# A change to a kernel

A Trainium2 kernel in raw Bass. Each change is traced through the code before it is run; then its result is given, and at the end why.

## The inputs

From the reference program:

~~~python
D_MODEL = 1024
BATCH = 1
SEQ = 256
DEPTH = 1
N_BRANCH = 4
BRANCH_W = D_MODEL // 4
POOL_WINDOWS = (2, 4, 8, 16)
POOL_GROUPS = len(POOL_WINDOWS)
POOL_GW = BRANCH_W // POOL_GROUPS
SG_HEADS = 4
SG_CHUNK = 128
SG_HD = BRANCH_W // SG_HEADS
CONV_WIDTH = 31
ATT_HEADS = 4
ATT_HD = BRANCH_W // ATT_HEADS
ATT_BLOCK = 128
COL_SIZES = (
    BRANCH_W,
    2 * BRANCH_W,
    2 * BRANCH_W,
    BRANCH_W,
    BRANCH_W,
    BRANCH_W,
    ATT_HEADS,
    N_BRANCH * D_MODEL,
)
COL_TOTAL = int(sum(COL_SIZES))
COL_SPLITS = tuple(int(i) for i in np.cumsum(COL_SIZES)[:-1])
N_EXPERTS = 64
TOP_K = 6
N_GROUPS = 8
TOPK_GROUPS = 4
EXPERT_FF = 256
SHARED_FF = 256
ROUTE_SCALE = 2.5
MOE_CHUNK = 128
EPS = 1e-6
N_MOD = 6
kernel_name = "hybrid_pool_sgmlp_conformer_fox_moe_adaln"
_drawn_inputs = setup_inputs
def setup_inputs(seed: int = 0) -> dict:
    key = jax.random.key(seed)
    ks = jax.random.split(key, 32)
    f32 = jnp.float32
    n = lambda i, shape: jax.random.normal(ks[i], shape, dtype=f32)
    L, D, E = DEPTH, D_MODEL, N_EXPERTS
    return {
        "x": n(0, (BATCH, SEQ, D)),
        "c": n(1, (BATCH, D)),
        "w_in": n(2, (L, D, COL_TOTAL)) * D ** -0.5,
        "b_f": 3.0 + 0.5 * n(3, (L, ATT_HEADS)),
        "pool_w": n(4, (L, POOL_GROUPS, POOL_GW, POOL_GW)) * POOL_GW ** -0.5,
        "pool_scale": 1.0 + 0.1 * n(5, (L, BRANCH_W)),
        "sg_ln_g": 1.0 + 0.1 * n(6, (L, BRANCH_W)),
        "sg_ln_b": 0.02 * n(7, (L, BRANCH_W)),
        "sg_w": n(8, (L, SG_HEADS, SG_CHUNK, SG_CHUNK)) * (0.5 * SG_CHUNK ** -0.5),
        "sg_b": 1.0 + 0.1 * n(9, (L, SG_HEADS, SG_CHUNK)),
        "conv_w": n(10, (L, CONV_WIDTH, BRANCH_W)) * CONV_WIDTH ** -0.5,
        "conv_b": 0.02 * n(11, (L, BRANCH_W)),
        "conv_ln_g": 1.0 + 0.1 * n(12, (L, BRANCH_W)),
        "conv_ln_b": 0.02 * n(13, (L, BRANCH_W)),
        "w_branch": n(14, (L, N_BRANCH, BRANCH_W, D)) * BRANCH_W ** -0.5,
        "w_out": n(15, (L, D, D)) * D ** -0.5,
        "mix_norm_g": 1.0 + 0.1 * n(16, (L, D)),
        "ffn_norm_g": 1.0 + 0.1 * n(17, (L, D)),
        "ada_w": n(18, (L, D, N_MOD * D)) * (0.5 * D ** -0.5),
        "ada_b": 0.02 * n(19, (L, N_MOD * D)),
        "router_w": n(20, (L, D, E)) * D ** -0.5,
        "router_bias": 0.01 * n(21, (L, E)),
        "exp_w1": n(22, (L, E, D, EXPERT_FF)) * D ** -0.5,
        "exp_w3": n(23, (L, E, D, EXPERT_FF)) * D ** -0.5,
        "exp_w2": n(24, (L, E, EXPERT_FF, D)) * EXPERT_FF ** -0.5,
        "shared_w1": n(25, (L, D, SHARED_FF)) * D ** -0.5,
        "shared_w3": n(26, (L, D, SHARED_FF)) * D ** -0.5,
        "shared_w2": n(27, (L, SHARED_FF, D)) * SHARED_FF ** -0.5,
        "final_norm_g": 1.0 + 0.1 * n(28, (D,)),
    }
def setup_inputs(seed=0):
    import zlib
    import numpy as np
    out = dict(_drawn_inputs(seed))
    spreads = {}
    factors = {'sg_ln_g': 3.095, 'sg_ln_b': 26.535, 'conv_b': 3.527, 'conv_ln_b': 3.761}
    for name, (base, spread) in spreads.items():
        noise = np.random.default_rng([zlib.crc32(name.encode()), seed]).standard_normal(out[name].shape)
        drawn = base * np.exp(spread * noise) if base else spread * noise
        out[name] = __import__('jax').numpy.asarray(drawn.astype(out[name].dtype))
    for name, factor in factors.items():
        out[name] = (out[name] * factor).astype(out[name].dtype)
    return out
~~~

## The kernel

This version passes the check below. Parts that the changes do not touch are left out, as marked.

~~~python
from contextlib import ExitStack
import concourse.bass as bass
from concourse import mybir
F32 = mybir.dt.float32
I32 = mybir.dt.int32
BF16 = mybir.dt.bfloat16
ALU = mybir.AluOpType
ACT = mybir.ActivationFunctionType
AX = mybir.AxisListType.X
P = 128
D = 1024
T = 256
TB = T // P
KD = D // P
BW = 256
NB = 4
# ... lines 17 to 19 left out
E = 64
# ... lines 21 to 24 left out
FF = 256
CAP = 64
PAIRS = E // 2
MAX_PASS = T // CAP
EPS = 1e-6
NEG = -1e30
COL = {"pool": 0, "sg_u": 256, "sg_v": 512, "conv_a": 768, "conv_g": 1024, "q": 1280, "k": 1536,
       "v": 1792, "f": 2048, "gate": 2052}
# ... lines 33 to 38 stand in the diff
LAG = 3
N_GATE = 16
def unit_plan():
    units = [("ada", i) for i in range(8)] + [("mix", i) for i in range(8)]
    for g in range(N_GATE):
# ... lines 44 to 57 stand in the diff
    C_W += _w
C_EARLY = C_AT["upper"]
# ... lines 60 to 66 left out
M_AT, M_W = {}, 0
# ... lines 68 to 71 left out
def decoder_layer(nc, a, out):
    with ExitStack() as ctx:
        def sb(name, shape, dt=F32):
            return ctx.enter_context(nc.sbuf_tensor(name, shape, dt))
        def sem(name):
            return ctx.enter_context(nc.semaphore(name))
        def carver(region, size):
            at = [0]
            def carve(*shape, parts=P):
# ... lines 81 to 88 left out
                names = "abcd"[:len(shape)]
                pattern = "p (" + " ".join(names) + ") -> p " + " ".join(names)
# ... lines 91 to 99 stand in the diff
        r_bias = sb("r_bias", [P, E])
        crep = sb("crep", [P, KD, 32])
        csig = sb("csig", [P, KD])
        cact = sb("cact", [P, KD])
        ada_b = sb("ada_b", [P, 256])
        part2 = sb("part2", [P, 2, 512])
# ... lines 106 to 118 left out
        n_pass = sb("n_pass", [P, 1], I32)
# ... lines 120 to 140 left out
        reg3 = sb("reg3", [P, 2 * D])
# ... lines 142 to 145 left out
        reg4 = sb("reg4", [P, 2 * D])
# ... lines 147 to 155 left out
        c6 = carver(reg6, W6)
        y = c6(NB, 2, T)
        gb = c6(2 * T)
# ... lines 159 to 169 left out
        c6 = carver(reg6, W6)
        c6(NB * 2 * T + 2 * T)
        take = c6(TB * P).bitcast(BF16).rearrange("p (b t s) -> p b t s", b=2, t=TB)
        xg = c6(2, KD, P)
        turned = c6(2, 2, P)
        give = c6(TB * P).bitcast(BF16).rearrange("p (b t s) -> p b t s", b=2, t=TB)
# ... lines 176 to 183 stand in the diff
        sg1, th, hid = c5(FF), c5(FF), c5(FF)
        y_rest.append(c5(512))
        c6 = carver(reg6, NB * 2 * T)
        score, sel, gt = c6(TB, E), c6(TB, E), c6(TB, E)
# ... lines 188 to 201 stand in the diff
        B_OUT = [0, 1, 2, 3]
        B_GATH, B_HID, B_Y = 4, 5, [6, 7]
        landed = [sem(f"landed{s}") for s in range(SLOTS)]
        w13_landed = [sem(f"w13_landed{r}") for r in range(RING_PAIRS)]
        w2_landed = [sem(f"w2_landed{r}") for r in range(RING_PAIRS)]
        w13_used = [sem(f"w13_used{r}") for r in range(RING_PAIRS)]
        w2_used = [sem(f"w2_used{r}") for r in range(RING_PAIRS)]
        names = """x_in const_in par_in ada_b_in misc_in late_in v_step a_step p_step
# ... lines 210 to 212 left out
            sgw_done sg_done sg_y pooled_done pool_mm pool_y zero_done
            csum_done conv_c cvar_done conv_var conv_rstd conv_n conv_sig conv_y
# ... lines 215 to 221 stand in the diff
        unit_read = [sem(f"unit_read{b}") for b in range(2)]
        def cn(name, lo=0, hi=None):
            at = C_AT[name]
            return const[:, at + lo:at + (CONST[name] if hi is None else hi)]
# ... lines 226 to 228 left out
        ident = cn("ident")
        def unit(u):
            return ring[:, SLOT[u], :]
        def linker(eng, s):
            count = [0]
            def link(ins):
                count[0] += 1
                ins.then_inc(s, 1)
                eng.wait_ge(s, count[0])
            return link
        def source(u):
            kind, i = u
            if kind == "ada":
                return a["ada_w"][0, :, i * 256:(i + 1) * 256].rearrange("(p k) n -> p k n", k=KD)
            if kind in ("mix", "gate"):
                c = COL[MIX[i]] if kind == "mix" else COL["gate"] + (i % 4) * D + (i // 4) * 256
                return a["w_in"][0, :, c:c + 256].rearrange("(p k) n -> p k n", k=KD)
            if kind == "branch":
# ... lines 247 to 259 stand in the diff
        @block.sync
        def _(sp):
            sp.dma_start(x_sb[:, :, :], a["x"][0].rearrange("(b p) d -> p b d", p=P)).then_inc(S["x_in"], 16)
            for u in UNITS:
                if u in BEFORE:
                    sp.wait_ge(*used_up(BEFORE[u]))
                src = source(u)
                dst = unit(u)
# ... lines 268 to 293 stand in the diff
                sp.dma_start(out[0, tb * P:(tb + 1) * P, hf * 512:(hf + 1) * 512],
                             h2[:, tb, hf * 512:(hf + 1) * 512]).then_inc(S["stored"], 16)
            sp.wait_ge(S["stored"], 64)
        @block.gpsimd
# ... lines 298 to 304 stand in the diff
            link(pool.memset(glu[:, :, 0:PAD], 0.0))
# ... lines 306 to 313 left out
            pool.wait_ge(S["xT_done"], 2 * KD)
# ... lines 315 to 320 stand in the diff
                .then_inc(S["final_in"], 16)
            pool.wait_ge(S["h2T_done"], 4)
            for i in range(2):
                pool.wait_ge(S["part_done"], i + 1)
                pool.tensor_tensor(h2, h2, parts[i], ALU.subtract).then_inc(S["rest_done"], 1)
        @block.scalar
        def _(act):
            link = linker(act, S["a_step"])
            act.dma_start(par[:, :], a["par"]).then_inc(S["par_in"], 16)
            act.dma_start(const[:, 0:C_EARLY], a["const"][:, 0:C_EARLY]).then_inc(S["const_in"], 16)
            act.dma_start(ada_b[:, :], a["ada_bp"]).then_inc(S["ada_b_in"], 16)
            act.wait_ge(S["par_in"], 16)
            act.activation(csig[:, :], pr("c"), ACT.Sigmoid).then_inc(S["c_sig"], 1)
# ... lines 334 to 336 left out
            act.activation(ssq[:, 2:4], ssq[:, 0:2], ACT.Copy, scale=1.0 / D).then_inc(S["x_sq"], 1)
# ... lines 338 to 419 left out
            for g in range(N_GATE):
# ... lines 421 to 423 left out
                act.activation(sig[:, g % (LAG + 2), :], ub(g)[:, :], ACT.Sigmoid).then_inc(unit_read[g % 2], 1)
                if g % 2 == 0 and g:
                    cast_out(g // 2 - 1)
                if g % 2:
# ... lines 428 to 431 left out
                    act.activation(part2[:, m % 2, :], bank[B_ADA][:, :], ACT.Copy).then_inc(S["part2_done"], 1)
                if g == CONV_AT:
# ... lines 434 to 436 left out
                    act.activation(sq_c[:, :, :], conv[:, :, :], ACT.Sigmoid).then_inc(S["conv_sig"], 1)
            cast_out(7)
            for tb in range(TB):
                for k in (2 * tb, 2 * tb + 1):
                    cols = slice((k % 2) * 512, (k % 2 + 1) * 512)
# ... lines 442 to 452 left out
            def h_part(i):
                act.activation(parts[i], h2, ACT.Copy).then_inc(S["part_done"], 1)
            h_part(0)
            act.wait_ge(S["sc_mm"], 1)
            act.activation(score[:, :, :].rearrange("p b e -> p (b e)"), bank[4][:, 0:TB * E], ACT.Sigmoid)\
# ... lines 458 to 504 stand in the diff
                    act.wait_ge(S["x3_done"], k + 1)
                    act.activation(junk[:, cols], x_sb[:, tb, cols], ACT.Square, accum_out=ssq[:, k:k + 1])\
# ... lines 507 to 510 left out
        def _(dve):
# ... lines 512 to 531 left out
            dve.wait_ge(S["misc_in"], 32)
            for h in range(HEADS):
                dve.tensor_tensor(sgw[:, h, :], sgw[:, h, :], cn("upper"), ALU.mult).then_inc(S["sgw_done"], 1)
# ... lines 535 to 568 left out
                dve.tensor_tensor(logit[:, h % 2, :], bank[4 + h][:, 0:384], cn("mask"), ALU.add)\
# ... lines 570 to 674 left out
            for tb in range(TB):
                for k in (2 * tb, 2 * tb + 1):
                    cols = slice((k % 2) * 512, (k % 2 + 1) * 512)
                    dve.wait_ge(S["out_mm"], k + 1)
# ... lines 679 to 683 left out
                    dve.tensor_tensor(x_sb[:, tb, cols], x_sb[:, tb, cols], gb[:, :], ALU.add).then_inc(S["x2_done"], 1)
# ... lines 685 to 693 left out
            def pick(vals, n, k, m_gt, m_eq, m_pre):
# ... lines 695 to 700 left out
                link(dve.tensor_scalar(need[:, :], need[:, :], -1.0, float(k), ALU.mult, ALU.add))
                for tb in range(TB):
                    link(dve.tensor_tensor_scan(m_pre[:, tb, :], cn("ones", 0, n), m_eq[:, tb, :], 0.0, ALU.mult, ALU.add))
# ... lines 704 to 709 stand in the diff
                for g in range(GROUPS):
# ... lines 711 to 715 left out
            link(dve.tensor_tensor(sel[:, :, :].rearrange("p b (g i) -> p (b g) i", g=GROUPS),
                                   sel[:, :, :].rearrange("p b (g i) -> p (b g) i", g=GROUPS),
                                   gt_g[:, :, :].rearrange("p b g -> p (b g)").unsqueeze(2).to_broadcast([P, TB * GROUPS, 8]),
# ... lines 719 to 797 stand in the diff
                    cols = slice((k % 2) * 512, (k % 2 + 1) * 512)
# ... lines 799 to 804 left out
                    dve.tensor_tensor(x_sb[:, tb, cols], x_sb[:, tb, cols], gb[:, :], ALU.add).then_inc(S["x3_done"], 1)
# ... lines 806 to 810 left out
                for hf in range(2):
                    cols = slice(hf * 512, (hf + 1) * 512)
                    dve.scalar_tensor_tensor(out=h2[:, tb, cols], in0=x_sb[:, tb, cols], scalar=rstd[:, 10 + tb:11 + tb],
                                             in1=final_g[:, cols], op0=ALU.mult, op1=ALU.mult).then_inc(S["fin_done"], 1)
        @block.tensor
        def _(pe):
            def mm(o, lhsT, rhs, start=True, stop=True):
                return pe.matmul(o, lhsT, rhs, start=start, stop=stop, skip_group_check=True)
            def ready(u):
                pe.wait_ge(landed[SLOT[u]], 16 * (FILLS[u] + 1))
            pe.wait_ge(S["const_in"], 16)
            def ada(i, b):
# ... lines 823 to 825 left out
                cols = slice((i % 2) * 256, (i % 2 + 1) * 256)
# ... lines 827 to 830 left out
                mm(bank[b][0:32, cols], sel_row, ada_b[:, :], start=False, stop=True).then_inc(S["ada_done"], 1)
# ... lines 832 to 835 left out
            for tb in range(TB):
                pe.wait_ge(S["xn_done"], tb + 1)
                for k in range(KD):
                    pe.transpose(bank[4 + k // 2][:, (k % 2) * T + tb * P:(k % 2) * T + (tb + 1) * P],
                                 xn[:, tb, k::KD],
                                 ident).then_inc(S["xT_done"], 1)
# ... lines 842 to 929 left out
            def branch(g):
# ... lines 931 to 944 left out
                ins.then_inc(S["branch_done"], 1)
# ... lines 946 to 971 left out
            for k in range(4):
                tb, hf = k // 2, k % 2
# ... lines 974 to 978 left out
                for j in range(KD):
                    pe.wait_ge(S["merged_done"], 3 * (j // 2 + 1))
# ... lines 981 to 988 stand in the diff
                for q in range(2):
                    for k in range(4):
                        ins = pe.transpose(bank[OUT_BANK[2 * tb + q]][:, k * P:(k + 1) * P],
                                           h2[:, tb, 4 * q + k::KD], ident)
# ... lines 993 to 995 left out
            for tb in range(TB):
# ... lines 997 to 1046 stand in the diff
                    ins = mm(bank[B_OUT[k]][:, :], give[:, b, tb, :], y_parts[:, i, hf * 512:(hf + 1) * 512],
# ... lines 1048 to 1102 stand in the diff
                scatter(1, k, True).then_inc(S["sum_done"], 1)
def constants():
# ... lines 1105 to 1107 left out
    c["ident"][:] = i == j
# ... lines 1109 to 1123 left out
def lay_out(inp):
    import numpy as np
    cols = [inp["c"][0].reshape(P, KD), inp["mix_norm_g"][0].reshape(P, KD)]
# ... lines 1127 to 1140 left out
    misc = np.concatenate([wf, sg_w, pool_w.reshape(P, -1)] + rows + [sg_bias.reshape(P, -1)], 1)
# ... lines 1142 to 1163 left out
~~~

## The check

Each version is built for the chip and then run in the instruction-level simulator with its race detector on. The run must end, and the outputs must be finite and agree with the reference within bounds. A version can fail by a data race, a semaphore race, a deadlock, NaN or inf, wrong values, a read of memory that it has not written, or a refusal by the build. The simulator fills memory that was never written with NaN and refuses most reads of bytes that still belong to an earlier tile.

## Change 1, to the kernel above

~~~diff
--- before.py
+++ after.py
@@ -33,6 +33,7 @@
 RING_PAIRS = 2
 SLOTS = 6 * RING_PAIRS
 STEPS = PAIRS // RING_PAIRS
+SPLIT = STEPS // 2
 UNIT = 2048
 MIX = ["conv_g", "conv_a", "q", "k", "v", "sg_v", "sg_u", "pool"]
 CONV_AT = 4
@@ -44,14 +45,16 @@
         if g % 4 == 3:
             units.append(("branch", g // 4))
         units += [("gate", g), ("ada", 8 + g)]
-    units += [("out", i) for i in range(4)] + [("sw1", 0), ("sw3", 0), ("sw2", 0)]
+    units += [("out", i) for i in range(4)] + [("sw1", 0), ("sw3", 0)]
     return units
 UNITS = unit_plan()
-SLOT = {u: i % SLOTS for i, u in enumerate(UNITS)}
+SHIFT = -len(UNITS) % SLOTS
+SLOT = {u: (i + SHIFT) % SLOTS for i, u in enumerate(UNITS)}
+LAST = {SLOT[u]: u for u in UNITS}
 BEFORE = {u: UNITS[i - SLOTS] for i, u in enumerate(UNITS) if i >= SLOTS}
 FILLS = {u: i // SLOTS for i, u in enumerate(UNITS)}
 CONST = {"ident": 128, "rows4": 128, "bias_sel": 24 * 32, "upper": 128, "strict": 128, "ones": 256,
-         "mask": 384, "inv": 512, "iota": 64, "thr": 3}
+         "inv": 512, "iota": 64, "thr": 3, "mask": 384}
 C_AT, C_W = {}, 0
 for _n, _w in CONST.items():
     C_AT[_n] = C_W
@@ -91,9 +94,10 @@
                 return flat.rearrange(pattern, **{x: d for x, d in zip(names, shape)})
             return carve
         ring = sb("ring", [P, SLOTS, UNIT])
-        const = sb("const", [P, C_W])
+        const_misc = sb("const_misc", [P, C_W + M_W])
+        const, misc = const_misc[:, 0:C_W], const_misc[:, C_W:C_W + M_W]
+        shared_w2 = const_misc[:, C_W + M_W - UNIT:]
         par = sb("par", [P, P_W])
-        misc = sb("misc", [P, M_W])
         x_sb = sb("x_sb", [P, TB, D])
         hT = sb("hT", [P, KD, T])
         router = sb("router", [P, KD, E])
@@ -176,8 +180,7 @@
         y_parts = c6(3 * D // 2).bitcast(BF16).rearrange("p (i d) -> p i d", i=3)
         y_rest = [c6(512)]
         ident_b = c6(P // 2).bitcast(BF16)
-        EP = E + 4
-        gate_parts = c6(TB * 3 * EP // 2).bitcast(BF16).rearrange("p (t i e) -> p t i e", t=TB, i=3)
+        gate_parts = c6(TB * 3 * E // 2).bitcast(BF16).rearrange("p (t i e) -> p t i e", t=TB, i=3)
         gate_pair = c6(2 * TB * 3).bitcast(BF16).rearrange("p (b t i e) -> p b t i e", b=2, t=TB, i=3)
         slot_gate = c6(2)
         c5 = carver(reg5, W5)
@@ -188,14 +191,13 @@
         eq, pre, picked = c6(TB, E), c6(TB, E), c6(TB, E)
         top = c6(TB, GROUPS, 8)
         gs, gt_g, eq_g, pre_g = (c6(TB, GROUPS) for _ in range(4))
-        pos = c6(TB, EP)
-        gates = c6(TB, EP)
-        gates_rest = c6(TB, EP)
+        pos = c6(TB, E)
+        gates = c6(TB, E)
+        gates_rest = c6(TB, E)
         hid_s = c6(TB, FF)
-        hT_flat = hT[:, :, :].rearrange("p k t -> p (k t)")
         parts = [r.bitcast(BF16).rearrange("p (b d) -> p b d", b=TB)
-                 for r in (reg3[:, 0:D], reg4[:, D:2 * D], hT_flat[:, 0:D])]
-        hidT_s = hT_flat[:, D:D + 2 * T].rearrange("p (b j t) -> p b j t", b=TB, j=2)
+                 for r in (reg3[:, 0:D], reg4[:, D:2 * D], part2[:, :, :].rearrange("p m n -> p (m n)"))]
+        hidT_s = gb.rearrange("p (b j t) -> p b j t", b=TB, j=2)
         bank = [ctx.enter_context(nc.psum_tensor(f"bank{i}", [P, 512], F32)) for i in range(8)]
         B_UNIT = [0, 1]
         B_ADA, B_CAST = 2, 3
@@ -215,7 +217,7 @@
             logits_done logit_done exp_done prob_done pT_done pT_read av_done av_y
             gb_done merged_done branch_done part2_done cast_done cast_read out_mm
             x2_done x2_sq x2_var x2_rstd h2_done h2T_done h2T_read
-            part_done rest_done sc_mm score_done picked_done rank_done npass_done sh_done sh_sig sh_hid sh_T sh_TT
+            part_done rest_done sc_mm score_done picked_done rank_done npass_done sh_done sh_sig sh_hid sh_T sh_TT sw2_in
             take_built pair_gates gate_mm slot_gated gathered gath_read sig1_done th_done hid_done turn_done turn_read
             give_read y0_done y_top y_less_top y_mid y_split pos_next sum_done ident_b_done x3_done x3_sq x3_var x3_rstd fin_done stored""".split()
         S = {n: sem(n) for n in names}
@@ -247,13 +249,12 @@
                 return a["w_branch"][0, :, :, i * 256:(i + 1) * 256].rearrange("n (j p) d -> p (n j) d", p=P)
             if kind == "out":
                 return a["w_out"][0, i * 256:(i + 1) * 256, :].rearrange("(j p) d -> p j d", p=P)
-            if kind == "sw2":
-                return a["shared_w2"][0].rearrange("(p j) d -> p (j d)", j=2)
             return a["shared_" + kind[1:]][0].rearrange("(p k) f -> p (k f)", k=KD)
         def used_up(u):
             kind, i = u
             return {"ada": (S["ada_done"], i + 1), "mix": (S["unit_done"], i + 1), "gate": (S["unit_done"], 9 + i),
-                    "branch": (S["branch_done"], 4 * i + 4), "out": (S["out_mm"], 4)}[kind]
+                    "branch": (S["branch_done"], 4 * i + 4), "out": (S["out_mm"], 4), "sw1": (S["sh_done"], TB),
+                    "sw3": (S["sh_done"], TB)}[kind]
         w13_src = [a[n][0].rearrange("e (p k) f -> e p (k f)", k=KD) for n in ("exp_w1", "exp_w3")]
         w2_src = a["exp_w2"][0].rearrange("e (p j) d -> e p (j d)", j=2)
         block = ctx.enter_context(nc.Block())
@@ -268,26 +269,37 @@
                 if len(src.shape) == 3:
                     dst = dst.rearrange("p (k n) -> p k n", k=src.shape[1])
                 sp.dma_start(dst, src).then_inc(landed[SLOT[u]], 16)
-            def load_pair(r, use, it):
-                first = it * (2 * RING_PAIRS) + 2 * r
-                sp.wait_ge(w13_used[r], use + 1)
+            def load_13(r, e, w, it):
+                sp.dma_start(ring[:, 6 * r + 2 * e + w, :],
+                             w13_src[w][bass.ds(it * (2 * RING_PAIRS) + (2 * r + e), 1)].rearrange("e p n -> (e p) n"))\
+                  .then_inc(w13_landed[r], 16)
+            def load_2(r, e, it):
+                sp.dma_start(ring[:, 6 * r + 4 + e, :],
+                             w2_src[bass.ds(it * (2 * RING_PAIRS) + (2 * r + e), 1)].rearrange("e p n -> (e p) n"))\
+                  .then_inc(w2_landed[r], 16)
+            def load_step(use, it):
+                for r in range(RING_PAIRS):
+                    sp.wait_ge(w13_used[r], use)
+                    for e in range(2):
+                        for w in range(2):
+                            load_13(r, e, w, it)
+                    sp.wait_ge(w2_used[r], use)
+                    for e in range(2):
+                        load_2(r, e, it)
+            for r in range(RING_PAIRS):
                 for e in range(2):
                     for w in range(2):
-                        sp.dma_start(ring[:, 6 * r + 2 * e + w, :],
-                                     w13_src[w][bass.ds(first + e, 1)].rearrange("e p n -> (e p) n"))\
-                          .then_inc(w13_landed[r], 16)
-                sp.wait_ge(w2_used[r], use + 1)
+                        sp.wait_ge(*used_up(LAST[6 * r + 2 * e + w]))
+                        load_13(r, e, w, 0)
                 for e in range(2):
-                    sp.dma_start(ring[:, 6 * r + 4 + e, :],
-                                 w2_src[bass.ds(first + e, 1)].rearrange("e p n -> (e p) n")).then_inc(w2_landed[r], 16)
-            with sp.Fori(0, STEPS - 1) as it:
-                for r in range(RING_PAIRS):
-                    load_pair(r, it, it)
+                    sp.wait_ge(*used_up(LAST[6 * r + 4 + e]))
+                    load_2(r, e, 0)
+            with sp.Fori(1, STEPS - 1) as it:
+                load_step(it, it)
             sp.wait_ge(S["npass_done"], 1)
             passes = sp.value_load(n_pass[0:1, 0:1], min_val=1, max_val=MAX_PASS)
             with sp.Fori(STEPS - 1, passes * STEPS) as use:
-                for r in range(RING_PAIRS):
-                    load_pair(r, use, use % STEPS)
+                load_step(use, use % STEPS)
             for k in range(4):
                 sp.wait_ge(S["fin_done"], k + 1)
                 tb, hf = k // 2, k % 2
@@ -298,7 +310,7 @@
         def _(pool):
             link = linker(pool, S["p_step"])
             pool.wait_ge(S["ada_done"], 4)
-            pool.dma_start(misc[:, :], a["misc"]).then_inc(S["misc_in"], 16)
+            pool.dma_start(misc, a["misc"]).then_inc(S["misc_in"], 16)
             pool.dma_start(const[:, C_EARLY:], a["const"][:, C_EARLY:]).then_inc(S["misc_in"], 16)
             pool.dma_start(router[:, :, :], a["router_w"][0].rearrange("(p k) e -> p k e", k=KD)).then_inc(S["late_in"], 16)
             pool.dma_start(r_bias[:, :], a["router_bias"][0:1, :].partition_broadcast(P)).then_inc(S["late_in"], 16)
@@ -315,6 +327,8 @@
             fill(qa[HD:KA, :, :], 1.0, 5)
             fill(ka[HD:KA, :, :], 1.0, 6)
             pool.wait_ge(S["sg_y"], 1)
+            pool.wait_ge(S["pool_mm"], 1)
+            pool.dma_start(shared_w2, a["shared_w2"][0].rearrange("(p j) d -> p (j d)", j=2)).then_inc(S["sw2_in"], 16)
             pool.dma_start(scale_f, a["ffn_norm_g"][0:1, :].partition_broadcast(P)).then_inc(S["late_in"], 16)
             pool.wait_ge(S["h2_done"], TB)
             pool.dma_start(final_g, a["final_norm_g"].rearrange("(o d) -> o d", o=1).partition_broadcast(P))\
@@ -458,47 +472,51 @@
                .then_inc(S["score_done"], 1)
             act.wait_ge(S["rest_done"], 1)
             h_part(1)
-            for tb in range(TB):
+            def shared_sigmoid(tb):
                 act.wait_ge(S["sh_done"], tb + 1)
                 act.activation(hid_s[:, tb, :], bank[5 + tb][:, 0:FF], ACT.Sigmoid).then_inc(S["sh_sig"], 1)
+            shared_sigmoid(0)
             act.wait_ge(S["rest_done"], 2)
             h_part(2)
+            shared_sigmoid(1)
             for q in range(2):
                 act.wait_ge(S["gathered"], q + 1)
-                act.activation(xg[:, 0, 4 * q:4 * q + 4, :].rearrange("p k s -> p (k s)"), bank[B_GATH][:, :], ACT.Copy)\
-                   .then_inc(S["gath_read"], 1)
+                act.activation(xg[:, 0, 4 * q:4 * q + 4, :].rearrange("p k s -> p (k s)"),
+                               bank[B_GATH if q == 0 else B_Y[1]][:, :], ACT.Copy).then_inc(S["gath_read"], 1)
+            def step(use):
+                for r in range(RING_PAIRS):
+                    n = use * RING_PAIRS + r
+                    nxt = (r + 1) % 2
+                    def copy_gathered(q):
+                        act.wait_ge(S["gathered"], 2 * n + (3 + q))
+                        act.activation(xg[:, nxt, 4 * q:4 * q + 4, :].rearrange("p k s -> p (k s)"),
+                                       bank[B_GATH][:, :], ACT.Copy).then_inc(S["gath_read"], 1)
+                    copy_gathered(0)
+                    act.wait_ge(w13_used[r], use + 1)
+                    act.activation(sg1[:, :], bank[B_HID][:, 0:FF], ACT.Sigmoid).then_inc(S["sig1_done"], 1)
+                    copy_gathered(1)
+                    act.wait_ge(S["turn_done"], n + 1)
+                    act.activation(turned[:, r, :, :].rearrange("p k s -> p (k s)"), bank[B_HID][:, 0:2 * P], ACT.Copy)\
+                       .then_inc(S["turn_read"], 1)
+                    act.activation(give[:, r, :, :].rearrange("p t s -> p (t s)"), bank[B_HID][:, 2 * P:4 * P], ACT.Copy)\
+                       .then_inc(S["give_read"], 1)
+                    act.wait_ge(S["y0_done"], n + 1)
+                    act.activation(y_parts[:, 0, 0:512], bank[B_Y[0]][:, :], ACT.Copy).then_inc(S["y_top"], 1)
+                    act.wait_ge(w2_used[r], use + 1)
+                    act.activation(y_parts[:, 0, 512:D], bank[B_Y[1]][:, :], ACT.Copy).then_inc(S["y_top"], 1)
+                    for hf in range(2):
+                        act.wait_ge(S["y_less_top"], 2 * n + (hf + 1))
+                        act.activation(y_parts[:, 1, hf * 512:(hf + 1) * 512], y_rest[hf], ACT.Copy)\
+                           .then_inc(S["y_mid"], 1)
+            with act.Fori(0, SPLIT) as use:
+                step(use)
             act.wait_ge(S["sh_T"], 1)
-            act.activation(hidT_s[:, :, :, :].rearrange("p b j t -> p (b j t)"), bank[7][:, :], ACT.Copy)\
+            act.activation(hidT_s[:, :, :, :].rearrange("p b j t -> p (b j t)"), bank[B_GATH][:, :], ACT.Copy)\
                .then_inc(S["sh_TT"], 1)
             act.wait_ge(S["npass_done"], 1)
             passes = act.value_load(n_pass[0:1, 0:1], min_val=1, max_val=MAX_PASS)
-            with act.Fori(0, passes) as ps:
-                with act.Fori(0, STEPS) as it:
-                    for r in range(RING_PAIRS):
-                        use = ps * (STEPS) + it
-                        n = use * RING_PAIRS + r
-                        nxt = (r + 1) % 2
-                        def copy_gathered(q):
-                            act.wait_ge(S["gathered"], 2 * n + (3 + q))
-                            act.activation(xg[:, nxt, 4 * q:4 * q + 4, :].rearrange("p k s -> p (k s)"),
-                                           bank[B_GATH][:, :], ACT.Copy).then_inc(S["gath_read"], 1)
-                        copy_gathered(0)
-                        act.wait_ge(w13_used[r], use + 2)
-                        act.activation(sg1[:, :], bank[B_HID][:, 0:FF], ACT.Sigmoid).then_inc(S["sig1_done"], 1)
-                        copy_gathered(1)
-                        act.wait_ge(S["turn_done"], n + 1)
-                        act.activation(turned[:, r, :, :].rearrange("p k s -> p (k s)"), bank[B_HID][:, 0:2 * P], ACT.Copy)\
-                           .then_inc(S["turn_read"], 1)
-                        act.activation(give[:, r, :, :].rearrange("p t s -> p (t s)"), bank[B_HID][:, 2 * P:4 * P], ACT.Copy)\
-                           .then_inc(S["give_read"], 1)
-                        act.wait_ge(S["y0_done"], n + 1)
-                        act.activation(y_parts[:, 0, 0:512], bank[B_Y[0]][:, :], ACT.Copy).then_inc(S["y_top"], 1)
-                        act.wait_ge(w2_used[r], use + 2)
-                        act.activation(y_parts[:, 0, 512:D], bank[B_Y[1]][:, :], ACT.Copy).then_inc(S["y_top"], 1)
-                        for hf in range(2):
-                            act.wait_ge(S["y_less_top"], 2 * n + (hf + 1))
-                            act.activation(y_parts[:, 1, hf * 512:(hf + 1) * 512], y_rest[hf], ACT.Copy)\
-                               .then_inc(S["y_mid"], 1)
+            with act.Fori(SPLIT, passes * STEPS) as use:
+                step(use)
             for tb in range(TB):
                 for k in (2 * tb, 2 * tb + 1):
                     cols = slice((k % 2) * 512, (k % 2 + 1) * 512)
@@ -704,6 +722,9 @@
                 link(dve.tensor_tensor(m_pre, m_pre, need[:, :].unsqueeze(2).to_broadcast([P, TB, n]), ALU.is_le))
                 link(dve.tensor_tensor(m_eq, m_eq, m_pre, ALU.mult))
                 return dve.tensor_tensor(m_gt, m_gt, m_eq, ALU.add)
+            dve.memset(give[:, 1, :, :], 0.0).then_inc(S["give_read"], 1)
+            dve.memset(y_parts[:, :, :], 0.0).then_inc(S["y_split"], 2)
+            dve.tensor_copy(ident_b, ident).then_inc(S["ident_b_done"], 1)
             dve.wait_ge(S["score_done"], 1)
             link(dve.tensor_tensor(sel[:, :, :], score[:, :, :], r_bias[:, :].unsqueeze(1).to_broadcast([P, TB, E]), ALU.add))
             for tb in range(TB):
@@ -719,79 +740,79 @@
                                    ALU.add))
             pick(sel[:, :, :], E, TOPK, picked[:, :, :], eq[:, :, :], pre[:, :, :]).then_inc(S["picked_done"], 1)
             dve.wait_ge(S["picked_done"], 1)
-            dve.tensor_copy(ident_b, ident).then_inc(S["ident_b_done"], 1)
             dve.wait_ge(S["rank_done"], 1)
             link(dve.scalar_tensor_tensor(out=pos[:, :, 0:E], in0=bank[4][:, 0:TB * E].rearrange("p (b e) -> p b e", b=TB),
                                           scalar=1.0, in1=picked[:, :, :], op0=ALU.add, op1=ALU.mult))
             link(dve.tensor_scalar(pos[:, :, 0:E], pos[:, :, 0:E], -1.0, None, ALU.add))
-            link(dve.tensor_scalar(pos[:, :, E:EP], pos[:, :, 0:4], -float(CAP), None, ALU.add))
             link(dve.tensor_reduce(most[:, :], bank[4][:, TB * E:(TB + 1) * E], AX, ALU.max))
             link(dve.tensor_tensor(over[:, :], most[:, 0:1].to_broadcast([P, 3]), cn("thr"), ALU.is_gt))
             link(dve.tensor_reduce(most[:, :], over[:, :], AX, ALU.add))
             dve.tensor_scalar(n_pass[:, :], most[:, :], 1.0, None, ALU.add).then_inc(S["npass_done"], 1)
             iota = cn("iota").unsqueeze(1).to_broadcast([P, 2, CAP])
-            def build(b, first, dyn):
+            def build(b, first, before):
+                sl = slice(first, first + 2) if isinstance(first, int) else bass.ds(first, 2)
+                if not isinstance(first, int):
+                    dve.wait_ge(S["pos_next"], before)
                 for tb in range(TB):
-                    sl = bass.ds(first, 2) if dyn else slice(first, first + 2)
                     pp = pos[:, tb, sl].unsqueeze(2).to_broadcast([P, 2, CAP])
                     dve.tensor_tensor(take[:, b, tb, :].rearrange("p (e s) -> p e s", e=2), iota, pp, ALU.is_equal)\
                        .then_inc(S["take_built"], 1)
-            def pair_gates(b, first, dyn):
-                sl = bass.ds(first, 2) if dyn else slice(first, first + 2)
+                dve.wait_ge(S["take_built"], before * 2 + 2)
+                dve.tensor_scalar(pos[:, :, sl], pos[:, :, sl], -float(CAP), None, ALU.add).then_inc(S["pos_next"], 1)
+            def pair_gates(b, first):
+                sl = slice(first, first + 2) if isinstance(first, int) else bass.ds(first, 2)
                 dve.tensor_copy(gate_pair[:, b, :, :, :].rearrange("p t i e -> p (t i) e"),
                                 gate_parts[:, :, :, sl].rearrange("p t i e -> p (t i) e")).then_inc(S["pair_gates"], 1)
-            build(0, 0, False)
-            build(1, 2, False)
+            build(0, 0, 0)
+            build(1, 2, 1)
             link(dve.tensor_tensor(gt[:, :, :], score[:, :, :], picked[:, :, :], ALU.mult))
             link(dve.tensor_reduce(wsum[:, :], gt[:, :, :], AX, ALU.add))
             link(dve.reciprocal(wsum[:, :], wsum[:, :]))
             link(dve.tensor_scalar(wsum[:, :], wsum[:, :], ROUTE_SCALE, None, ALU.mult))
             link(dve.tensor_tensor(gates[:, :, 0:E], gt[:, :, :], wsum[:, :].unsqueeze(2).to_broadcast([P, TB, E]), ALU.mult))
-            link(dve.tensor_copy(gates[:, :, E:EP], gates[:, :, 0:4]))
             link(dve.tensor_copy(gate_parts[:, :, 0, :], gates[:, :, :]))
             link(dve.tensor_tensor(gates_rest[:, :, :], gates[:, :, :], gate_parts[:, :, 0, :], ALU.subtract))
             link(dve.tensor_copy(gate_parts[:, :, 1, :], gates_rest[:, :, :]))
             link(dve.tensor_tensor(gate_parts[:, :, 2, :], gates_rest[:, :, :], gate_parts[:, :, 1, :], ALU.subtract))
-            pair_gates(0, 0, False)
-            pair_gates(1, 2, False)
+            pair_gates(0, 0)
+            pair_gates(1, 2)
             for tb in range(TB):
                 dve.wait_ge(S["sh_sig"], tb + 1)
                 link(dve.tensor_tensor(hid_s[:, tb, :], hid_s[:, tb, :], bank[5 + tb][:, 0:FF], ALU.mult))
                 dve.tensor_tensor(hid_s[:, tb, :], hid_s[:, tb, :], bank[5 + tb][:, FF:2 * FF], ALU.mult)\
                    .then_inc(S["sh_hid"], 1)
-            dve.memset(give[:, 1, :, :], 0.0).then_inc(S["give_read"], 1)
-            dve.memset(y_parts[:, :, :], 0.0).then_inc(S["y_split"], 2)
+            def step(use):
+                for r in range(RING_PAIRS):
+                    n = use * RING_PAIRS + r
+                    dve.wait_ge(S["sig1_done"], n + 1)
+                    dve.tensor_tensor(th[:, :], sg1[:, :], bank[B_HID][:, 0:FF], ALU.mult).then_inc(S["th_done"], 1)
+                    dve.wait_ge(S["th_done"], n + 1)
+                    dve.wait_ge(S["gate_mm"], n + 1)
+                    dve.tensor_copy(slot_gate[:, r:r + 1], bank[B_Y[0]][:, 0:1]).then_inc(S["slot_gated"], 1)
+                    dve.wait_ge(S["slot_gated"], n + 1)
+                    dve.scalar_tensor_tensor(out=hid[:, :], in0=th[:, :], scalar=slot_gate[:, r:r + 1],
+                                             in1=bank[B_HID][:, FF:2 * FF], op0=ALU.mult, op1=ALU.mult)\
+                       .then_inc(S["hid_done"], 1)
+                    dve.wait_ge(S["turn_done"], n + 1)
+                    first = (use + 1) % STEPS * (2 * RING_PAIRS) + 2 * r
+                    build(r, first, n + 2)
+                    pair_gates(r, first)
+                    for hf in range(2):
+                        cols = slice(hf * 512, (hf + 1) * 512)
+                        dve.wait_ge(S["y_top"], 2 * n + (hf + 1))
+                        dve.tensor_tensor(y_rest[hf], bank[B_Y[hf]][:, :], y_parts[:, 0, cols], ALU.subtract)\
+                           .then_inc(S["y_less_top"], 1)
+                    for hf in range(2):
+                        cols = slice(hf * 512, (hf + 1) * 512)
+                        dve.wait_ge(S["y_mid"], 2 * n + (hf + 1))
+                        dve.tensor_tensor(y_parts[:, 2, cols], y_rest[hf], y_parts[:, 1, cols], ALU.subtract)\
+                           .then_inc(S["y_split"], 1)
+            with dve.Fori(0, SPLIT) as use:
+                step(use)
+            dve.wait_ge(S["npass_done"], 1)
             passes = dve.value_load(n_pass[0:1, 0:1], min_val=1, max_val=MAX_PASS)
-            with dve.Fori(0, passes) as ps:
-                with dve.Fori(0, STEPS) as it:
-                    for r in range(RING_PAIRS):
-                        use = ps * (STEPS) + it
-                        n = use * RING_PAIRS + r
-                        dve.wait_ge(S["sig1_done"], n + 1)
-                        dve.tensor_tensor(th[:, :], sg1[:, :], bank[B_HID][:, 0:FF], ALU.mult).then_inc(S["th_done"], 1)
-                        dve.wait_ge(S["th_done"], n + 1)
-                        dve.wait_ge(S["gate_mm"], n + 1)
-                        dve.tensor_copy(slot_gate[:, r:r + 1], bank[B_Y[0]][:, 0:1]).then_inc(S["slot_gated"], 1)
-                        dve.wait_ge(S["slot_gated"], n + 1)
-                        dve.scalar_tensor_tensor(out=hid[:, :], in0=th[:, :], scalar=slot_gate[:, r:r + 1],
-                                                 in1=bank[B_HID][:, FF:2 * FF], op0=ALU.mult, op1=ALU.mult)\
-                           .then_inc(S["hid_done"], 1)
-                        dve.wait_ge(S["turn_done"], n + 1)
-                        build(r, it * (2 * RING_PAIRS) + (2 * r + 4), True)
-                        pair_gates(r, it * (2 * RING_PAIRS) + (2 * r + 4), True)
-                        for hf in range(2):
-                            cols = slice(hf * 512, (hf + 1) * 512)
-                            dve.wait_ge(S["y_top"], 2 * n + (hf + 1))
-                            dve.tensor_tensor(y_rest[hf], bank[B_Y[hf]][:, :], y_parts[:, 0, cols], ALU.subtract)\
-                               .then_inc(S["y_less_top"], 1)
-                        for hf in range(2):
-                            cols = slice(hf * 512, (hf + 1) * 512)
-                            dve.wait_ge(S["y_mid"], 2 * n + (hf + 1))
-                            dve.tensor_tensor(y_parts[:, 2, cols], y_rest[hf], y_parts[:, 1, cols], ALU.subtract)\
-                               .then_inc(S["y_split"], 1)
-                dve.wait_ge(S["take_built"], (ps + 1) * (2 * PAIRS) + 4)
-                dve.tensor_scalar(pos[:, :, :], pos[:, :, :], -float(CAP), None, ALU.add).then_inc(S["pos_next"], 1)
-                dve.wait_ge(S["pos_next"], ps + 1)
+            with dve.Fori(SPLIT, passes * STEPS) as use:
+                step(use)
             dve.wait_ge(S["final_in"], 16)
             for tb in range(TB):
                 for k in (2 * tb, 2 * tb + 1):
@@ -981,8 +1002,6 @@
                     w = unit(("out", j // 2))
                     ins = mm(bank[OUT_BANK[k]][:, :], merged[:, j, tb * P:(tb + 1) * P],
                              w[:, (j % 2) * D + hf * 512:(j % 2) * D + (hf + 1) * 512], j == 0, j == KD - 1)
-                    if k == 0 and j == 0:
-                        ins.then_inc(w13_used[0], 1)
                 ins.then_inc(S["out_mm"], 1)
             for tb in range(TB):
                 pe.wait_ge(S["h2_done"], tb + 1)
@@ -997,50 +1016,41 @@
                 for k in range(KD):
                     ins = mm(bank[4][:, tb * E:(tb + 1) * E], hT[:, k, tb * P:(tb + 1) * P], router[:, k, :],
                              k == 0, k == KD - 1)
-                    if tb == 0 and k == 0:
-                        ins.then_inc(w2_used[0], 1)
             ins.then_inc(S["sc_mm"], 1)
             for u in (("sw1", 0), ("sw3", 0)):
                 ready(u)
             lo = SLOT[("sw1", 0)]
             sw13 = ring[:, lo:lo + 2, :].rearrange("p w (k f) -> p w k f", k=KD)
-            for tb in range(TB):
+            def shared_hidden(tb):
                 for k in range(KD):
                     ins = mm(bank[5 + tb][:, :].rearrange("p (w f) -> p w f", w=2), hT[:, k, tb * P:(tb + 1) * P],
                              sw13[:, :, k, :], k == 0, k == KD - 1)
                 ins.then_inc(S["sh_done"], 1)
+            shared_hidden(0)
             pe.wait_ge(S["picked_done"], 1)
-            mm(bank[4][:, 0:E], cn("strict"), picked[:, 0, :]).then_inc(w13_used[1], 1)
+            mm(bank[4][:, 0:E], cn("strict"), picked[:, 0, :])
             mm(bank[4][:, E:2 * E], cn("ones", 0, P), picked[:, 0, :], True, False)
             mm(bank[4][:, E:2 * E], cn("strict"), picked[:, 1, :], False, True)
             mm(bank[4][:, 2 * E:3 * E], cn("ones", 0, P), picked[:, 0, :], True, False)
             mm(bank[4][:, 2 * E:3 * E], cn("ones", 0, P), picked[:, 1, :], False, True).then_inc(S["rank_done"], 1)
-            def gather(b, q):
+            shared_hidden(1)
+            def gather(b, q, to=B_GATH):
                 for k in range(4):
                     for tb in range(TB):
                         for i in range(3):
-                            ins = mm(bank[B_GATH][:, k * P:(k + 1) * P], parts[i][:, tb, 4 * q + k::KD],
+                            ins = mm(bank[to][:, k * P:(k + 1) * P], parts[i][:, tb, 4 * q + k::KD],
                                      take[:, b, tb, :], tb == 0 and i == 0, tb == 1 and i == 2)
                 ins.then_inc(S["gathered"], 1)
             pe.wait_ge(S["npass_done"], 1)
             pe.wait_ge(S["take_built"], 2)
             pe.wait_ge(S["part_done"], 3)
             gather(0, 0)
-            pe.wait_ge(S["gath_read"], 1)
-            gather(0, 1)
+            gather(0, 1, B_Y[1])
+            pe.wait_ge(S["give_read"], 1)
+            pe.wait_ge(S["y_split"], 2)
+            for k in range(4):
+                mm(bank[B_OUT[k]][:, :], give[:, 1, 0, :], y_parts[:, 0, 0:512], True, False)
             pe.wait_ge(S["sh_hid"], TB)
-            for tb in range(TB):
-                for j in range(2):
-                    ins = pe.transpose(bank[7][:, (2 * tb + j) * P:(2 * tb + j + 1) * P], hid_s[:, tb, j::2], ident)
-            ins.then_inc(S["sh_T"], 1)
-            ready(("sw2", 0))
-            pe.wait_ge(S["sh_TT"], 1)
-            for k in range(4):
-                tb, hf = k // 2, k % 2
-                for j in range(2):
-                    ins = mm(bank[B_OUT[k]][:, :], hidT_s[:, tb, j, :],
-                             unit(("sw2", 0))[:, j * D + hf * 512:j * D + (hf + 1) * 512], j == 0, False)
-            ins.then_inc(w2_used[1], 1)
             def scatter(b, k, stop=False):
                 tb, hf = k // 2, k % 2
                 for i in range(3):
@@ -1048,55 +1058,69 @@
                              False, stop and i == 2)
                 return ins
             pe.wait_ge(S["ident_b_done"], 1)
-            passes = pe.value_load(n_pass[0:1, 0:1], min_val=1, max_val=MAX_PASS)
-            with pe.Fori(0, passes) as ps:
-                with pe.Fori(0, STEPS) as it:
-                    for r in range(RING_PAIRS):
-                        use = ps * (STEPS) + it
-                        n = use * RING_PAIRS + r
-                        nxt = (r + 1) % 2
-                        pe.wait_ge(S["take_built"], 2 * n + 4)
-                        pe.wait_ge(S["gath_read"], 2 * n + 2)
-                        gather(nxt, 0)
-                        pe.wait_ge(w13_landed[r], (use + 1) * 64)
-                        pe.wait_ge(S["give_read"], n + 1)
-                        w13 = ring[:, 6 * r:6 * r + 4, :].rearrange("p (e w) (k f) -> p e w k f", e=2, k=KD)
-                        for k in range(KD):
+            def step(use):
+                for r in range(RING_PAIRS):
+                    n = use * RING_PAIRS + r
+                    nxt = (r + 1) % 2
+                    pe.wait_ge(S["take_built"], 2 * n + 4)
+                    pe.wait_ge(S["gath_read"], 2 * n + 2)
+                    gather(nxt, 0)
+                    pe.wait_ge(w13_landed[r], (use + 1) * 64)
+                    pe.wait_ge(S["give_read"], n + 1)
+                    w13 = ring[:, 6 * r:6 * r + 4, :].rearrange("p (e w) (k f) -> p e w k f", e=2, k=KD)
+                    for k in range(KD):
+                        for e in range(2):
+                            q = CAP * e
+                            ins = mm(bank[B_HID][q:q + CAP, :].rearrange("p (w f) -> p w f", w=2),
+                                     xg[:, r, k, q:q + CAP], w13[:, e, :, k, :], k == 0, k == KD - 1)
+                    ins.then_inc(w13_used[r], 1)
+                    pe.wait_ge(S["y_split"], 2 * n + 2)
+                    pe.wait_ge(S["pair_gates"], n + 1)
+                    for e in range(2):
+                        q = CAP * e
+                        for tb in range(TB):
+                            for i in range(3):
+                                ins = mm(bank[B_Y[0]][q:q + CAP, 0:1], take[:, r, tb, q:q + CAP],
+                                         gate_pair[:, r, tb, i, e:e + 1], tb == 0 and i == 0, tb == 1 and i == 2)
+                    ins.then_inc(S["gate_mm"], 1)
+                    pe.wait_ge(S["gath_read"], 2 * n + 3)
+                    gather(nxt, 1)
+                    scatter(nxt, 0)
+                    scatter(nxt, 1)
+                    pe.wait_ge(S["hid_done"], n + 1)
+                    for tb in range(TB):
+                        mm(bank[B_HID][:, (2 + tb) * P:(3 + tb) * P], take[:, r, tb, :], ident_b)
+                    for j in range(2):
+                        ins = pe.transpose(bank[B_HID][:, j * P:(j + 1) * P], hid[:, j::2], ident)
+                    ins.then_inc(S["turn_done"], 1)
+                    scatter(nxt, 2)
+                    scatter(nxt, 3)
+                    pe.wait_ge(S["turn_read"], n + 1)
+                    pe.wait_ge(w2_landed[r], (use + 1) * 32)
+                    for hf in range(2):
+                        for j in range(2):
                             for e in range(2):
                                 q = CAP * e
-                                ins = mm(bank[B_HID][q:q + CAP, :].rearrange("p (w f) -> p w f", w=2),
-                                         xg[:, r, k, q:q + CAP], w13[:, e, :, k, :], k == 0, k == KD - 1)
-                        ins.then_inc(w13_used[r], 1)
-                        pe.wait_ge(S["y_split"], 2 * n + 2)
-                        pe.wait_ge(S["pair_gates"], n + 1)
-                        for e in range(2):
-                            q = CAP * e
-                            for tb in range(TB):
-                                for i in range(3):
-                                    ins = mm(bank[B_Y[0]][q:q + CAP, 0:1], take[:, r, tb, q:q + CAP],
-                                             gate_pair[:, r, tb, i, e:e + 1], tb == 0 and i == 0, tb == 1 and i == 2)
-                        ins.then_inc(S["gate_mm"], 1)
-                        pe.wait_ge(S["gath_read"], 2 * n + 3)
-                        gather(nxt, 1)
-                        scatter(nxt, 0)
-                        scatter(nxt, 1)
-                        pe.wait_ge(S["hid_done"], n + 1)
-                        for tb in range(TB):
-                            mm(bank[B_HID][:, (2 + tb) * P:(3 + tb) * P], take[:, r, tb, :], ident_b)
-                        for j in range(2):
-                            ins = pe.transpose(bank[B_HID][:, j * P:(j + 1) * P], hid[:, j::2], ident)
-                        ins.then_inc(S["turn_done"], 1)
-                        scatter(nxt, 2)
-                        scatter(nxt, 3)
-                        pe.wait_ge(S["turn_read"], n + 1)
-                        pe.wait_ge(w2_landed[r], (use + 1) * 32)
-                        for hf in range(2):
-                            for j in range(2):
-                                for e in range(2):
-                                    q = CAP * e
-                                    ins = mm(bank[B_Y[hf]][q:q + CAP, :], turned[:, r, j, q:q + CAP],
-                                             ring[:, 6 * r + 4 + e, j * D + hf * 512:j * D + (hf + 1) * 512], j == 0, j == 1)
-                            ins.then_inc(w2_used[r] if hf else S["y0_done"], 1)
+                                ins = mm(bank[B_Y[hf]][q:q + CAP, :], turned[:, r, j, q:q + CAP],
+                                         ring[:, 6 * r + 4 + e, j * D + hf * 512:j * D + (hf + 1) * 512], j == 0, j == 1)
+                        ins.then_inc(w2_used[r] if hf else S["y0_done"], 1)
+            with pe.Fori(0, SPLIT) as use:
+                step(use)
+            pe.wait_ge(S["gath_read"], 2 * RING_PAIRS * SPLIT + 2)
+            for tb in range(TB):
+                for j in range(2):
+                    ins = pe.transpose(bank[B_GATH][:, (2 * tb + j) * P:(2 * tb + j + 1) * P], hid_s[:, tb, j::2], ident)
+            ins.then_inc(S["sh_T"], 1)
+            pe.wait_ge(S["sw2_in"], 16)
+            pe.wait_ge(S["sh_TT"], 1)
+            for k in range(4):
+                tb, hf = k // 2, k % 2
+                for j in range(2):
+                    mm(bank[B_OUT[k]][:, :], hidT_s[:, tb, j, :],
+                       shared_w2[:, j * D + hf * 512:j * D + (hf + 1) * 512], False, False)
+            passes = pe.value_load(n_pass[0:1, 0:1], min_val=1, max_val=MAX_PASS)
+            with pe.Fori(SPLIT, passes * STEPS) as use:
+                step(use)
             last = passes * (2 * PAIRS)
             pe.wait_ge(S["y_split"], last + 2)
             for k in range(4):
~~~

### Trace

1. The hunks in order.
   - Plan: `SPLIT` = 8; `sw2` leaves UNITS; `SHIFT` and `LAST` appear; `mask` moves to the end of CONST.
   - SBUF: `const` and `misc` become views of `const_misc`; `shared_w2` is its last 2048 columns. EP becomes E. `parts[2]` moves from hT to `part2`; `hidT_s` moves from hT to `gb`.
   - SP: `used_up` gains sw1 and sw3; the ring prologue waits per slot; `load_step` waits `use`, not `use + 1`.
   - Pool: DMA into `shared_w2` after `sg_y` and `pool_mm`.
   - ACT: one sigmoid moves after `h_part(2)`; the second gathered half comes from bank 7; the loop is split at 8.
   - DVE: memsets and ident_b move early; pos decrements per pair.
   - PE: `shared_hidden(1)` moves after rank; zero matmuls open banks 0-3; the shared product runs mid-loop.

2. Slots. UNITS holds 16 + 36 + 4 + 2 = 58. SHIFT = -58 % 12 = 2. The out units (52..55) get slots 6..9, sw1 slot 10, sw3 slot 11. `lo` = 10, so `ring[:, lo:lo + 2, :]` is in range. Slots 0..5 end with units 46..51: ada 21, gate 14, ada 22, branch 3, gate 15, ada 23. A rotation keeps `i // 12` as the count of earlier fills, so `ready` is consistent.

3. Can an expert load overwrite a unit in use? The prologue waits for slot 0 `ada_done` 22, slot 1 `unit_done` 23, slot 2 `ada_done` 23, slot 3 `branch_done` 16, slot 4 `unit_done` 24, slot 5 `ada_done` 24, slots 6..9 `out_mm` 4, slots 10, 11 `sh_done` 2. Each is attached to the last consuming matmul of that unit or to a later matmul on PE, and the Trainium skill's PSUM page says that matmuls complete in program order and that updates attached to an engine instruction fire on its completion. The `branch` calls are left out; the formula is the one used for earlier branch units. Each LAST wait covers its slot.

4. Ring counts. PE's step `use` takes `w13_used[r]` to use + 1, the removed extra increments being gone. Load 1 waits 1, load 7 waits 7, load 15 waits 15: the previous use is finished. ACT waits use + 1. Landing totals are (use + 1) * 64 and * 32, and no DMA of the next use is issued before the consumer's increment, so no wait is filled early. Loads cover 0, 1..14, 15..passes*16-1, each once.

5. Can SP's `sh_done` 2 wait cause a cycle? PE reaches `shared_hidden(1)` after `picked_done`; DVE gets there from `score_done`, and ACT from `sc_mm`. None needs an expert load, and ring half 0 has already been issued. ACT does h_part(1), sigmoid 0, `rest_done` 2, h_part(2), sigmoid 1; PE's sh(1) does not wait for ACT's parts. No cycle.

6. Does the hT read of `shared_hidden(1)` race with the third part? `parts[2]` is now `part2`: 1024 fp32 = 2 x 1024 bf16, the right size. Former readers of part2 are the cast matmuls; ACT runs `cast_out(7)` earlier in its own program, and the lines inside are left out. hT is no longer overwritten, so the read is safe.

7. Banks before the loop. gather(0, 0) goes to bank 4 after `npass_done`, so DVE's rank reads are done. gather(0, 1) goes to bank 7; its earlier contents predate hT, which the router has consumed. ACT reads `bank[B_GATH if q == 0 else B_Y[1]]`, matching. Step 0 waits `gath_read` 2 before reusing bank 4; bank 7 is next written later still. Banks 5 and 6 are held until `sh_hid` TB, which PE waits for before the loop.

8. Zero matmuls. `give[:, 1, 0, :]` and `y_parts[:, 0, 0:512]` are memset, then `give_read` 1 and `y_split` 2 are waited for. start=True covers 128 partitions and 512 columns of each bank 0-3, so later start=False products add to zeros. ACT's first overwrite of y_parts waits for `y0_done`, a later PE instruction.

9. Do the early memsets strike live data in reg6? On DVE they follow the h2 computation, hence out_mm and the readers of y and merged. In the earlier layout the same regions could already be written while h2 was being split, so h2 is not among them. The tiles at lines 159-169 are left out; no printed line reads one afterwards.

10. pos. build(0, 0, 0) brings `take_built` to 2, waits 2, decrements columns 0:2, `pos_next` 1. build(1, 2, 1) waits 4, `pos_next` 2. Step n waits `pos_next` n + 2, then `take_built` 2n + 6. At n = 0 that is 2 and 6, both produced; at n = 16, 18 and 38. At use 15, r = 0, first = 16 % 16 * 4 = 0: pass 2 sees pos less 64, as needed. The largest slice is 62:64. take[r] is rewritten only after `turn_done`, past its last reader.

11. Middle section. After use 7, gathers number 2 + 32 = 34 and PE waits 2*2*8 + 2 = 34, so bank 4 is free. The transposes of hid_s raise `sh_T`; ACT copies 512 columns into gb as 2 x 2 x 128 and raises `sh_TT`; PE waits for it before step 8 rewrites bank 4. ACT sits at `sh_T` only after its step 7, whose needs PE and DVE meet already. hid_s ends at column 1856 of 2048, below gb. gb is next written by DVE in the tail, after PE is finished reading it.

12. Does `shared_w2` destroy anything needed? C_W = 2499 and mask starts at 2115; the view starts at C_W + M_W - 2048, so strict, ones, inv, iota and thr survive if M_W >= 1664. M_W's definition is left out; moving mask last fits a spill into mask alone, and mask is printed only in the attention logits.

13. Are the misc readers done by then? PE reads of sgw and pool_w precede `sg_done` and `pool_mm`; row and bias reads feed `sg_y`; mask at line 568 precedes the later DVE block. How many increments `sg_y` and `pool_mm` have is left out, so a wait for 1 cannot be shown complete here. PE waits `sw2_in` 16, the full increment, before reading.

14. Tail and operands. The final `y_split` target is 64 * passes + 2, equal to 2 per n plus the initial 2. DVE gains its `npass_done` wait before value_load. The shared operands are F32 in SBUF, and const and misc keep column slicing. The `shared_w2` columns were written by the earlier const and misc DMAs, which `misc_in` 32 on DVE orders before `sg_y`.

15. Weighing: no printed line produces a fault. The riskiest new access is the Pool DMA into `shared_w2` over misc and mask; `pool.wait_ge(S["sg_y"], 1)` and `pool.wait_ge(S["pool_mm"], 1)` are the lines that close it, with a data race as the residual risk. The forecast is a pass.

Verdict before the run: it passes the check (chance of passing: 77 in 100).

### Result

The version passed the check.

## Why change 1 passed

A near version failed with a data race:

~~~text
RaceCondition: Single-core race (core 0)
WRITE(hT) without proper synchronization with prior op READ(hT) which is PE instruction #836, but this WRITE is only synchronized with PE instructions through #830.
Prior Instruction I-2542 :  PE Matmult out=[dt.float32@bank6_set:[[512, 128], [1, 512]]] in=[dt.float32@ring_set+20480:[[24576, 128], [2048, 2], [1, 256]], dt.float32@hT_set+128:[[2048, 128], [1, 128]]] start_tensor_calc=True stop_tensor_calc=False tile_size=(128, 128) tile_position=(0, 0) 
[cut]
~~~

From that version to this one:

~~~diff
--- before.py
+++ after.py
@@ -196,7 +196,6 @@
         gates_rest = c6(TB, E)
         hid_s = c6(TB, FF)
-        hT_flat = hT[:, :, :].rearrange("p k t -> p (k t)")
         parts = [r.bitcast(BF16).rearrange("p (b d) -> p b d", b=TB)
-                 for r in (reg3[:, 0:D], reg4[:, D:2 * D], hT_flat[:, 0:D])]
+                 for r in (reg3[:, 0:D], reg4[:, D:2 * D], part2[:, :, :].rearrange("p m n -> p (m n)"))]
         hidT_s = gb.rearrange("p (b j t) -> p b j t", b=TB, j=2)
         bank = [ctx.enter_context(nc.psum_tensor(f"bank{i}", [P, 512], F32)) for i in range(8)]
~~~

The place most easily broken is the third split of h2. In PE's order `shared_hidden(1)` now comes after the rank matmuls, and it still reads `hT[:, k, tb * P:(tb + 1) * P]`. ACT's `h_part(2)` writes `parts[2]` after `act.wait_ge(S["rest_done"], 2)`, a count raised by Pool's subtraction, which says nothing about those matmuls; the ACT wait on `sh_done` 2 comes only afterwards, in `shared_sigmoid(1)`.

The near version kept `hT_flat[:, 0:D]` as `parts[2]`. Its message shows the pair: a PE matmul into bank6 reading `hT_set+128` and the ring, which is `bank[5 + tb]` with tb = 1, and a WRITE(hT) synchronized with PE only through #830 while the reader is #836. The cut message does not name the writer; likely it is `h_part(2)`.

In this version the third entry is `part2[:, :, :].rearrange("p m n -> p (m n)")`, so `h_part(2)` no longer writes hT. The old kernel wrote the same hT columns safely because ACT waited for `sh_done` of both blocks before `h_part(2)`. `part2` is last filled in the gate loop and read out before by work whose waits are partly left out; the run reports no race there. The rule, that a write must be ordered after an earlier read, comes from the message.

On a chip. No chip run of this version is shown, and a pass in the simulator leaves that open.

The trace in hindsight. The forecast was right. Step 6 decided it: it asks about exactly this pair and closes it with the move to `part2`. Step 14's target holds on a recount: "64 * passes" is `passes * (2 * PAIRS)` with PAIRS = 32, and "equal to 2 per n plus the initial 2" is right. One detail of step 13 is false: it puts the mask read at line 568, which is among the left-out lines, and the printed read is line 569; its argument does not change. Step 12 rested on the left-out M_W, step 13 on the left-out increments of `sg_y` and `pool_mm`, step 9 on left-out reg6 tiles, step 6 on the inside of `cast_out`, step 3 on `branch`. The pass settles these for the checker only; the doubt about the DMA into `shared_w2` is settled there too.

To carry over. When a matmul group is moved later on PE, list every buffer it reads and check that each engine that reuses those bytes is ordered after the moved group, for example by a wait for its own increment or for a later PE matmul's, or no longer writes there.
